# A change to a kernel

A Trainium2 kernel in Tile. Each change is traced through the code before it is run; then its result is given, and at the end why.

## The inputs

From the reference program:

~~~python
D_MODEL = 1024
BATCH = 1
SEQ = 256
DEPTH = 2
HEAD_DIM = 64
HEADS_PER_GROUP = 8
DILATION_GROUPS = ((128, 1), (512, 4), (2048, 16))
N_GROUPS = len(DILATION_GROUPS)
N_ATTN_HEADS = N_GROUPS * HEADS_PER_GROUP
QKV_WIDTH = N_ATTN_HEADS * HEAD_DIM
ATTN_OUT = HEADS_PER_GROUP * HEAD_DIM
CONV_WIDTH = D_MODEL
CONV_K = 3
D_FF = ((8 * D_MODEL // 3) + 127) // 128 * 128
IN_WIDTH = 3 * QKV_WIDTH + 3 * CONV_WIDTH + 2 * D_MODEL
NUM_BUCKETS = 32
MAX_DISTANCE = 2048
BLOCK = 128
N_SUB = 3
EPS = 1e-6
NEG_INF = -1e30
DEPTH_2 = 1
CHUNK = 64
N_HEADS = 16
N_KV_HEADS = 4
WINDOW = 128
WINDOW_CHUNKS = WINDOW // CHUNK
N_BUCKETS = 32
MAX_DISTANCE_2 = 128
LRU_WIDTH = D_MODEL
LRU_BLOCKS = 16
LRU_BLOCK = LRU_WIDTH // LRU_BLOCKS
CONV_WIDTH_2 = 4
LRU_C = 8.0
D_FF_2 = 2816
RMS_EPS = 1e-6
Q_W = N_HEADS * HEAD_DIM
KV_W = N_KV_HEADS * HEAD_DIM
IN_W = Q_W + 2 * KV_W + 2 * LRU_WIDTH
N_BRANCHES = 2
NEG_INF_2 = -1e30
_drawn_inputs = setup_inputs
def setup_inputs(seed=0):
    out = dict(first_inputs(seed))
    for name, value in second_inputs(seed + 1).items():
        if name != "x":
            out[name + "_2"] = value
    return out
def setup_inputs(seed=0):
    import zlib
    import numpy as np
    out = dict(_drawn_inputs(seed))
    spreads = {}
    factors = {'rg_a_b_2': 4.374, 'attn_sinks_2': 8.0, 'ffn2_post_g_2': 3.552}
    for name, (base, spread) in spreads.items():
        noise = np.random.default_rng([zlib.crc32(name.encode()), seed]).standard_normal(out[name].shape)
        drawn = base * np.exp(spread * noise) if base else spread * noise
        out[name] = __import__('jax').numpy.asarray(drawn.astype(out[name].dtype))
    for name, factor in factors.items():
        out[name] = (out[name] * factor).astype(out[name].dtype)
    return out
~~~

## The kernel

This version passes the check below. Parts that the changes do not touch are left out, as marked.

~~~python
from contextlib import ExitStack
import concourse.bass as bass
import concourse.tile as tile
from concourse import mybir
from concourse._compat import with_exitstack
from concourse.masks import make_identity
F32 = mybir.dt.float32
F32R = mybir.dt.float32r
AF = mybir.ActivationFunctionType
ALU = mybir.AluOpType
AX = mybir.AxisListType
D = 1024
S = 256
DFF = 2816
# ... lines 15 to 24 stand in the diff
    ("ada_b", 144), ("norm_g", 48), ("final_g", 8), ("conv_w", 48),
    ("pre0", 8), ("pre1", 8), ("pre2", 8), ("post0", 8), ("post1", 8), ("post2", 8),
    ("conv_w_2", 32), ("conv_b_2", 8), ("rg_a_b", 8), ("rg_x_b", 8), ("lam", 8),
    ("b_gate", 16), ("sinks", 16),
]:
    PCOL[_name] = (_n, _n + _w)
    _n += _w
# ... lines 32 to 42 stand in the diff
        if p < 2:
# ... lines 44 to 86 stand in the diff
    nc = tc.nc
    ctx.enter_context(tc.manual_schedule())
    order = weight_order()
    one = ctx.enter_context(tc.tile_pool(name="one", bufs=1))
    rawp = ctx.enter_context(tc.tile_pool(name="rawp", bufs=NBUF_RAW))
    wp = ctx.enter_context(tc.tile_pool(name="wp", bufs=NBUF_W))
    tp = ctx.enter_context(tc.tile_pool(name="tp", bufs=2))
    dramp = ctx.enter_context(tc.tile_pool(name="dramp", bufs=1, space=bass.MemoryType.DRAM))
    psp = ctx.enter_context(tc.tile_pool(name="psp", bufs=8, space=bass.MemoryType.PSUM))
    uid = [0]
    def name(s):
        uid[0] += 1
        return f"{s}_{uid[0]}"
    def psum(label="x"):
        n = name(f"ps_{label}")
        return psp.tile([128, 512], F32, tag="ps", name=n)
    def temp(tag, cols=S, bufs=2, dt=F32):
        bufs = 6 if tag == "w" else bufs
        return tp.tile([128, cols], dt, tag=tag, name=name(tag), bufs=bufs)
    x = one.tile([128, 8, S], F32, tag="x", name="x")
    prm = one.tile([128, NPAR], F32, tag="prm", name="prm")
    cs = one.tile([128, D], F32, tag="cs", name="cs")
    modr = one.tile([128, 144], F32, tag="modr", name="modr")
    eff = one.tile([128, 144], F32, tag="eff", name="eff")
    ident = one.tile([128, 128], F32, tag="ident", name="ident")
    ones = one.tile([128, 128], F32, tag="ones", name="ones")
    epst = one.tile([128, 1], F32, tag="epst", name="epst")
    a6 = one.tile([128, 8], F32, tag="a6", name="a6")
    pg = one.tile([128, 24], F32, tag="pg", name="pg")
    spc = one.tile([128, 8], F32, tag="spc", name="spc")
    U = [one.tile([128, 3 + S], F32, tag=f"U{i}", name=f"U{i}") for i in range(3)]
    strips = dramp.tile([40, 384], F32, tag="strips", name="strips")
    def P(n, i=None, w=1):
        a, b = PCOL[n]
# ... lines 121 to 127 stand in the diff
    V, A = nc.vector, nc.scalar
    def f32(ap):
        return ap.bitcast(F32)
    def split(hi, lo, src):
        A.activation(hi, src, AF.Copy)
        V.tensor_tensor(lo, src, f32(hi), op=ALU.subtract)
    class Stream:
# ... lines 135 to 139 left out
                t = rawp.tile([128, 2048], F32, tag="raw", name=f"raw{self.dma}")
# ... lines 141 to 143 left out
        def prep(self):
            i = self.done
            src = self.raw[i // 2][:, (i % 2) * 1024:(i % 2 + 1) * 1024]
            key = order[i]
            if key[0] == "a":
# ... lines 149 to 156 stand in the diff
                split(hi, lo, src)
                self.ready[i] = (hi, lo)
            self.done += 1
# ... lines 160 to 187 stand in the diff
        if hooks:
            try:
                next(hooks[0])
            except StopIteration:
                hooks.pop(0)
    def drain_hooks():
        while hooks:
            run_hooks()
    held = {}
    def mm(key, nk, n, src, post=True):
        xh, xl, cols = src
        ps = psum("".join(map(str, key)) + f"n{n}")
        for k in range(nk):
            b = n * nk + k
            kk = key + (b // 8,)
            if b % 8 == 0 or kk not in held:
                held.clear()
                held[kk] = ws.next(kk)
            hi, lo = held[kk]
            w, wl = hi[:, b % 8], lo[:, b % 8]
            nc.tensor.matmul(ps[:, :cols], w, xh[:, k, :cols], start=k == 0, stop=False)
            nc.tensor.matmul(ps[:, :S], w, xl[:, k, :S], start=False, stop=False)
            nc.tensor.matmul(ps[:, :cols], wl, xh[:, k, :cols], start=False, stop=k == nk - 1)
        if post:
            run_hooks()
        return ps
    class Norm:
        pass
    cur = Norm()
    def rstd_of(acc, tag):
        ps = psum()
# ... lines 219 to 223 left out
        V.tensor_tensor(t, r0, r0, op=ALU.mult)
        V.scalar_tensor_tensor(t, t, -0.5, v, op0=ALU.mult, op1=ALU.mult)
        V.scalar_tensor_tensor(r, t, 1.5, r0, op0=ALU.add, op1=ALU.mult)
        return r
    def square_sum(acc, src, n, scale=None):
        if n == 0:
            A.activation(acc, src, AF.Square, **({} if scale is None else {"scale": scale}))
            return
# ... lines 232 to 254 stand in the diff
    def bc(r, n=2):
        return r[:, None, :].to_broadcast([128, n, S])
    def norm_chain():
        c = cur
        h2 = area("D0", 4096, F32R).rearrange("p (j k n) -> p j k n", j=2, n=S)
        c.HH, c.HL = h2[:, 0], h2[:, 1]
        if c.final is None:
            c.rstd = rstd_of(c.acc, "rstd")
        else:
# ... lines 264 to 271 left out
            V.tensor_scalar(v, a2, 1.0 / D, EPS, op0=ALU.mult, op1=ALU.add)
            V.tensor_tensor(t, r0, r0, op=ALU.mult)
            V.scalar_tensor_tensor(t, t, -0.5, v, op0=ALU.mult, op1=ALU.mult)
            V.scalar_tensor_tensor(r2, t, 1.5, r0, op0=ALU.add, op1=ALU.mult)
# ... lines 276 to 322 stand in the diff
            t = blocks(area(tag, n * S, F32R))
            st += [(t, k) for k in range(n)]
        class Act:
            def __init__(self, first):
                self.at = st[first:first + NF]
            def __getitem__(self, idx):
# ... lines 329 to 338 stand in the diff
            y, b = front(put, 2 * f + 1)
            if b is None:
                V.tensor_tensor(a, y, s, op=ALU.mult)
# ... lines 342 to 344 left out
        drain_hooks()
        src = (AH, AL, S)
# ... lines 347 to 355 left out
    def leave_second(gain, nxt):
        st = {}
# ... lines 358 to 390 left out
    def transposes(pairs, dst):
        for c in range(0, len(pairs), 4):
            part = pairs[c:c + 4]
# ... lines 394 to 401 left out
    def spread_sums(rb):
        ps = psum()
        for tb in range(2):
            nc.tensor.transpose(ps[:, tb * 128:(tb + 1) * 128], rb[:, tb].rearrange("p e d -> p (e d)"), ident)
        R = temp("R", S)
        A.activation(R, ps[:, :S], AF.Copy)
        return R
    def finish_heads(po, R, oh, ol):
        o = temp("w")
        pv = po.rearrange("p (tb e t) -> p e tb t", tb=2, e=2)
        for e in range(2):
            h = slice(64 * e, 64 * e + 64)
            V.tensor_tensor(reverse(o[h]), pv[h, e],
                            R[h].rearrange("p (tb t) -> p tb t", tb=2), op=ALU.mult)
# ... lines 416 to 429 stand in the diff
        f2 = area("D2", 3840)
# ... lines 431 to 453 stand in the diff
                ns = 128 * (tb + 1)
                pl = [psum() for _ in range(2 + tb)]
                outs = ([pl[0][:, :256], pl[0][:, 256:], pl[1][:, :256]] if tb == 0 else pl)
                for g in range(3):
                    q = slice(tb * 128, tb * 128 + 128)
                    ph, plo = KP[0][:, g, :, :ns], KP[1][:, g, :, :ns]
# ... lines 460 to 465 left out
                for g in range(3):
                    o = outs[g].rearrange("p (e s) -> p e s", e=2)
                    for e in range(2):
                        V.tensor_tensor_reduce(
# ... lines 470 to 477 stand in the diff
            yield
            transposes([LG1[:, e, g * 256 + b * 128:g * 256 + (b + 1) * 128]
                        for b in range(2) for g in range(3) for e in range(2)], PT1)
            R = spread_sums(rb)
# ... lines 482 to 488 left out
            for i in range(6):
                c = i * 256
# ... lines 491 to 519 stand in the diff
            t = temp("w")
            A.activation(t, pc[:, :S], AF.Copy)
            ph = mm(("in", l), 8, 52 + i, hs)
            V.tensor_tensor(u[:, 3:], ph[:, :S], t, op=ALU.mult)
            y = temp("w")
            w = [P("conv_w", (l * 3 + j) * 8 + i) for j in range(3)]
            V.tensor_scalar(y, u[:, 3:], w[2], None, op0=ALU.mult)
            V.scalar_tensor_tensor(y, u[:, 2:2 + S], w[1], y, op0=ALU.mult, op1=ALU.add)
            V.scalar_tensor_tensor(y, u[:, 1:1 + S], w[0], y, op0=ALU.mult, op1=ALU.add)
# ... lines 529 to 551 stand in the diff
        ps = [psum() for _ in range(2)]
        for half, key in enumerate(keys):
            hi, lo = (w.rearrange("p k n -> p (k n)").rearrange("p (k n) -> p k n", n=256) for w in ws.next(key))
            for b in range(2):
                c = slice(b * 128, b * 128 + 128)
                for k in range(4):
                    kk = half * 4 + k
                    o = ps[b][:, :256]
                    nc.tensor.matmul(o, cur.HH[:, kk, c], hi[:, k], start=kk == 0, stop=False)
                    nc.tensor.matmul(o, cur.HL[:, kk, c], hi[:, k], start=False, stop=False)
                    nc.tensor.matmul(o, cur.HH[:, kk, c], lo[:, k], start=False, stop=kk == 7)
            run_hooks()
# ... lines 564 to 577 stand in the diff
            return (i, 4 + i) if i < 4 else (4 + i, 8 + i)
# ... lines 579 to 596 stand in the diff
                V.tensor_copy(snk[:, e:e + 1], P("sinks", h))
            for tb in range(2):
                ns = 128 * (tb + 1)
                q = slice(tb * 128, tb * 128 + 128)
# ... lines 601 to 609 stand in the diff
                                           ALU.add, ALU.max, mx[:, e:e + 1])
                softmax_rows(lgs[tb], mx[:, :2], snk, tb, rb)
            if i + 2 < 8:
                load_bias(i + 2)
            yield
            yield
            transposes([lgs[0][:, e] for e in range(2)] + [lgs[1][:, e, :128] for e in range(2)], ptz[0])
            transposes([lgs[1][:, e, 128:] for e in range(2)], ptz[1])
            R = spread_sums(rb)
            yield
            po = psum()
            vc = slice(j * 128, j * 128 + 128)
            nc.tensor.matmul(po[:, :256], VV[:, 0, vc], ptz[0][:, :256], start=True, stop=True)
# ... lines 623 to 702 stand in the diff
                V.scalar_tensor_tensor(Rw[:, c], Rw[:, c], 1.0, dt, op0=ALU.add, op1=ALU.mult)
                V.scalar_tensor_tensor(XCt[:, c], Rw[:, c], 1.0, XCt[:, c], op0=ALU.add, op1=ALU.mult)
                yield
            A.activation(XCt, XCt, AF.Sqrt, scale=-1.0)
            A.activation(Gt, Gt, AF.Gelu_apprx_tanh)
            yield
            for m in range(0, 2048, 512):
                c = slice(m, m + 512)
                V.tensor_tensor(Iw[:, c], Iw[:, c], XCt[:, c], op=ALU.mult)
                for i in range(m // S, m // S + 2):
                    b = slice(i * S, i * S + S)
# ... lines 714 to 797 stand in the diff
            mixer1(l, lv)
        else:
            ffn(2 * l + s // 2, lv)
    ffn(4, leave_second(pg[:, 0:8], entries[7]))
# ... lines 802 to 813 left out
def _strips():
    import numpy as np
    onehot = np.zeros((128, 4, 384), np.float32)
    smask = np.zeros((8, 3, 384), np.float32)
# ... lines 818 to 821 left out
        onehot[_bucket_first(np.maximum(rel, 0)), g, i] = 1.0
# ... lines 823 to 825 left out
def pack(inp):
    import numpy as np
    order = weight_order()
# ... lines 829 to 836 left out
    mats = {}
# ... lines 838 to 848 left out
    mats["ao2",] = f["w_attn_out_2"][0][rows]
    for t, key in enumerate(order):
        dst = wts[t // 2, :, t % 2]
        kind = key[0]
# ... lines 853 to 858 stand in the diff
                w, c = f["w_in"][l], (24 + 4 * g + 2 * p) * 128
            else:
                w, c, half = in2, 1280, key[1]
# ... lines 862 to 879 left out
    par = np.zeros((128, NPAR), np.float32)
# ... lines 881 to 894 left out
    tabs = np.zeros((128, 4, 128), np.float32)
# ... lines 896 to 898 left out
    onehot, smask = _strips()
    xT = np.ascontiguousarray(f["x"][0].T.reshape(8, 128, S).transpose(1, 0, 2))
    return [wts.reshape(-1, 128, 2048), xT, np.ascontiguousarray(f["c"]), par, tabs, onehot, smask]
def kernel(**inputs):
# ... lines 903 to 908 left out
    args = [nc.dram_tensor(n, a.shape, F32, kind="ExternalInput").ap() for n, a in zip(names, packed)]
    args.append(nc.dram_tensor("out", (128, 8, S), F32, kind="ExternalOutput").ap())
# ... lines 911 to 915 left out
~~~

## The check

Each version is built for the chip and then run in the instruction-level simulator with its race detector on. The run must end, and the outputs must be finite and agree with the reference within bounds. A version can fail by a data race, a semaphore race, a deadlock, NaN or inf, wrong values, a read of memory that it has not written, or a refusal by the build. The simulator fills memory that was never written with NaN and refuses most reads of bytes that still belong to an earlier tile. Tile gives a tile its slot at its first write; tiles of one tag take their slots in the order in which the code first writes them, while other ready work may be reordered; a deadlock over slots is found when the kernel is built.

## Change 1, to the kernel above

~~~diff
--- before.py
+++ after.py
@@ -15,10 +15,10 @@
 NF = DFF // 128
 EPS = 1e-6
 NEG = -1e30
-NBUF_RAW = 4
+NBUF_RAW = 3
 NBUF_W = 5
 LEAD = NBUF_W - 1
-N_SPECIAL = 6
+N_SPECIAL = 12
 PCOL = {}
 _n = 0
 for _name, _w in [
@@ -32,11 +32,11 @@
 NPAR = _n
 def _ffn_order(i):
     o = []
-    for f in range(NF):
+    for f in range(4 if i == 0 else 0, NF):
         o += [("g", i, f), ("u", i, f)]
     return o + [("d", i, j) for j in range(NF)]
 def _mix1_order(l):
-    o = []
+    o = [("in", l, 60 + i) for i in range(16)]
     for p in range(4):
         o += [("in", l, 12 + 4 * g + p) for g in range(3)]
         o += [("in", l, 4 * g + p) for g in range(3)]
@@ -44,43 +44,45 @@
             o += [("v", l, g, p, half) for g in range(3) for half in range(2)]
     for i in range(8):
         o += [("in", l, 44 + i), ("in", l, 52 + i), ("in", l, 36 + i)]
-    o += [("in", l, 60 + i) for i in range(16)]
+    o += [("ao", l, i) for i in range(4)]
     o += [("co", l, i) for i in range(8)]
-    o += [("ao", l, i) for i in range(4)]
     o += [("wo", l, i) for i in range(8)]
     return o
 def _mix2_order():
-    o = [("in2", 8), ("in2", 9)] + [("in2", i) for i in range(4)]
-    o += [("v2", 0), ("v2", 1)]
-    o += [("in2", i) for i in range(4, 8)]
-    o += [("in2", 12 + i) for i in range(16)]
-    o += [("rg", 0), ("rg", 1)]
-    o += [("gt", i) for i in range(16)]
+    o = [("in2", 12 + i) for i in range(16)]
+    o += [("rg", 0), ("rg", 1), ("in2", 8), ("in2", 9), ("v2", 0), ("v2", 1)]
+    for i in range(8):
+        o += [("in2", i), ("gt", 8 + i)]
+    o += [("gt", i) for i in range(8)]
     o += [("ao2", i) for i in range(8)]
     o += [("lo", i) for i in range(8)]
     o += [("wo2", i) for i in range(8)]
     return o
-def _spread(main, extra, first, last):
-    out, n = [], len(extra)
-    done = 0
+def _start_order():
+    o = []
+    for k in range(8):
+        o += [("a", 0, 8 + k), ("a", 0, k), ("s", k)]
+    return o
+def weight_order():
+    subs = [(l, s) for l in range(2) for s in range(3)]
+    main, ends, extra = [], [], []
+    for i, (l, s) in enumerate(subs):
+        part = _mix1_order(l) if s == 1 else _ffn_order(2 * l + s // 2)
+        ends.append(len(main) + len(part) - (8 if s == 1 else NF))
+        main += part
+        kinds = [(l, s, 2)]
+        if i + 1 < len(subs):
+            kinds += [(*subs[i + 1], 1), (*subs[i + 1], 0)]
+        extra.append([("a", kl, ks * 24 + kind * 8 + j) for kl, ks, kind in kinds for j in range(8)])
+    flat = [(t, end - 6) for part, end in zip(extra, ends) for t in part]
+    at = {}
+    n0, rate = len(extra[0]), (ends[-1] - 30 - ends[0]) / (len(flat) - len(extra[0]))
+    for j, (t, end) in enumerate(flat):
+        pos = 2 + (ends[0] - 8) * j / n0 if j < n0 else ends[0] + (j - n0) * rate
+        at.setdefault(int(min(pos, end)), []).append(t)
+    out = _start_order()
     for i, m in enumerate(main):
-        out.append(m)
-        want = n if i + 1 >= last else max(0, (i + 1 - first) * n // (last - first))
-        while done < min(n, want):
-            out.append(extra[done])
-            done += 1
-    return out + extra[done:]
-def weight_order():
-    def ada(l, sub, kind):
-        return [("a", l, sub * 24 + kind * 8 + i) for i in range(8)]
-    subs = [(l, s) for l in range(2) for s in range(3)]
-    out = ada(0, 0, 1) + ada(0, 0, 0)
-    for i, (l, s) in enumerate(subs):
-        main = _mix1_order(l) if s == 1 else _ffn_order(2 * l + s // 2)
-        extra = ada(l, s, 2)
-        if i + 1 < len(subs):
-            extra += ada(*subs[i + 1], 1) + ada(*subs[i + 1], 0)
-        out += _spread(main, extra, 8, 90 if s == 1 else 42)
+        out += [m] + at.get(i, [])
     return out + _ffn_order(4) + _mix2_order() + _ffn_order(5)
 @with_exitstack
 def tile_two_blocks(ctx: ExitStack, tc: tile.TileContext, wts, xT, cvec, par, tabs, onehot, smask, out):
@@ -121,7 +123,7 @@
         return prm[:, a:b] if i is None else prm[:, a + i:a + i + w]
     def blocks(t, n=S):
         return t.rearrange("p (k n) -> p k n", n=n)
-    AREA = {"D0": 16, "D1": 18, "D2": 16, "D3": 12, "D4": 12, "S0": 8}
+    AREA = {"D0": 16, "D1": 18, "D2": 16, "D3": 12, "D4": 8, "D5": 16, "S0": 8}
     def area(tag, cols, dt=F32):
         assert cols <= AREA[tag] * S
         return one.tile([128, cols], dt, tag=tag, name=name(tag))
@@ -149,8 +151,10 @@
                 col = key[1] * 72 + key[2]
                 V.scalar_tensor_tensor(src, src, 1.0, cs, op0=ALU.mult, op1=ALU.mult,
                                        accum_out=modr[:, col:col + 1])
-                if key[2] % 8 == 7:
-                    self.modulate(key[1], key[2] // 24, key[2] % 24 // 8)
+                if i < START:
+                    self.modulate(0, 0, key[2] // 8, key[2] % 8, 1)
+                elif key[2] % 8 == 7:
+                    self.modulate(key[1], key[2] // 24, key[2] % 24 // 8, 0, 8)
             else:
                 hi = wp.tile([128, 1024], F32R, tag="whi", name=f"whi{i}")
                 lo = wp.tile([128, 1024], F32R, tag="wlo", name=f"wlo{i}")
@@ -160,28 +164,30 @@
             if i % 2 == 1 or self.done == len(order):
                 self.raw.pop(i // 2)
                 self.load()
-        def modulate(self, l, sub, kind):
-            c = l * 72 + sub * 24 + kind * 8
-            e = eff[:, c:c + 8]
-            V.tensor_tensor(e, modr[:, c:c + 8], P("ada_b", c, 8), op=ALU.add)
+        def modulate(self, l, sub, kind, j, w):
+            c = l * 72 + sub * 24 + kind * 8 + j
+            e = eff[:, c:c + w]
+            V.tensor_tensor(e, modr[:, c:c + w], P("ada_b", c, w), op=ALU.add)
             if kind == 1:
-                V.scalar_tensor_tensor(e, e, 1.0, P("norm_g", (l * 3 + sub) * 8, 8), op0=ALU.add, op1=ALU.mult)
+                V.scalar_tensor_tensor(e, e, 1.0, P("norm_g", (l * 3 + sub) * 8 + j, w), op0=ALU.add, op1=ALU.mult)
             if kind == 2 and sub != 1:
                 V.tensor_scalar(e, e, 0.5, None, op0=ALU.mult)
         def next(self, key):
             while order[self.pos][0] == "a":
                 self.pos += 1
             assert order[self.pos] == key, (order[self.pos], key)
-            i, n = self.pos, 0
-            while self.done < len(order) and (self.done <= i or n < LEAD):
+            i = self.pos
+            lead = LEAD if i >= START - 6 else 0
+            while self.done < len(order):
                 j = self.done
                 n = sum(1 for q in range(i + 1, j + 1) if order[q][0] != "a")
-                if j > i and n > LEAD:
+                if j > i and (n > lead or lead == 0):
                     break
                 self.prep()
             self.pos += 1
             hi, lo = self.ready.pop(i)
             return hi.rearrange("p (k n) -> p k n", n=128), lo.rearrange("p (k n) -> p k n", n=128)
+    START = len(_start_order())
     ws = Stream()
     hooks = []
     def run_hooks():
@@ -232,23 +238,30 @@
         sq = temp("w")
         A.activation(sq, src, AF.Square, **({} if scale is None else {"scale": scale}))
         V.tensor_tensor(acc, acc, sq, op=ALU.add)
-    def enter_start(gain, shift, final=None):
+    def enter_start(gain, shift, final=None, by_block=False):
         nonlocal cur
         cur = Norm()
         cur.gain, cur.shift, cur.final = gain, shift, final
+        cur.special = 18 if by_block else N_SPECIAL
         cur.cols = S + 2 if shift is not None else S
         cur.acc = temp("acc", bufs=1)
         if final is not None:
             cur.acc2 = temp("acc2", bufs=1)
         cur.XH = blocks(one.tile([128, 8 * (S + 2)], F32R, tag="XH", name=name("XH")), S + 2)
         cur.XL = blocks(area("S0", 2048, F32R))
-        if shift is not None:
-            V.tensor_copy(cur.XH[:, :, S], shift)
-            V.tensor_tensor(cur.XH[:, :, S + 1], shift, f32(cur.XH[:, :, S]), op=ALU.subtract)
-    def enter_block(n):
+        if shift is not None and not by_block:
+            enter_shift(0, 8)
+    def enter_shift(n, w):
+        sh = cur.shift[:, n:n + w]
+        V.tensor_copy(cur.XH[:, n:n + w, S], sh)
+        V.tensor_tensor(cur.XH[:, n:n + w, S + 1], sh, f32(cur.XH[:, n:n + w, S]), op=ALU.subtract)
+    def enter_block(n, sums=True):
         A.activation(cur.XH[:, n, :S], x[:, n], AF.Copy, scale=cur.gain[:, n:n + 1])
         V.scalar_tensor_tensor(cur.XL[:, n], x[:, n], cur.gain[:, n:n + 1], f32(cur.XH[:, n, :S]),
                                op0=ALU.mult, op1=ALU.subtract)
+        if sums:
+            enter_sums(n)
+    def enter_sums(n):
         square_sum(cur.acc, x[:, n], n)
         if cur.final is not None:
             square_sum(cur.acc2, x[:, n], n, cur.final[:, n:n + 1])
@@ -276,47 +289,86 @@
             c.rstd = temp("rstd", bufs=1)
             V.tensor_tensor(c.rstd, r2, c.rx, op=ALU.mult)
         yield
-        ht = blocks(temp("ht", 4 * S, 1))
-        for n in range(0, 8, 2):
-            t3 = ht[:, n % 4:n % 4 + 2]
-            V.tensor_tensor(t3, x[:, n:n + 2], bc(c.rstd), op=ALU.mult)
+        for n in range(8):
+            z, g = temp("w"), c.gain[:, n:n + 1]
+            V.scalar_tensor_tensor(z, x[:, n], g, c.rstd, op0=ALU.mult, op1=ALU.mult)
             if c.shift is not None:
-                for j in range(2):
-                    V.tensor_scalar(t3[:, j], t3[:, j], c.gain[:, n + j:n + j + 1], c.shift[:, n + j:n + j + 1],
-                                    op0=ALU.mult, op1=ALU.add)
-                split(c.HH[:, n:n + 2], c.HL[:, n:n + 2], t3)
+                sh = c.shift[:, n:n + 1]
+                A.activation(c.HH[:, n], z, AF.Identity, bias=sh)
+                V.scalar_tensor_tensor(c.HL[:, n], z, sh, f32(c.HH[:, n]), op0=ALU.add, op1=ALU.subtract)
             else:
-                for j in range(2):
-                    g = c.gain[:, n + j:n + j + 1]
-                    A.activation(c.HH[:, n + j], t3[:, j], AF.Copy, scale=g)
-                    V.scalar_tensor_tensor(c.HL[:, n + j], t3[:, j], g, f32(c.HH[:, n + j]),
-                                           op0=ALU.mult, op1=ALU.subtract)
+                split(c.HH[:, n], c.HL[:, n], z)
             yield
         if c.final is not None:
-            for n in range(0, 8, 2):
-                V.tensor_tensor(x[:, n:n + 2], x[:, n:n + 2], bc(c.rx), op=ALU.mult)
-                for j in range(2):
-                    V.tensor_scalar(x[:, n + j], x[:, n + j], c.final[:, n + j:n + j + 1], None, op0=ALU.mult)
+            for n in range(8):
+                V.scalar_tensor_tensor(x[:, n], x[:, n], c.final[:, n:n + 1], c.rx, op0=ALU.mult, op1=ALU.mult)
                 yield
     def source(i):
-        if i < N_SPECIAL:
+        if i < cur.special:
             return (cur.XH, cur.XL, cur.cols)
         return (cur.HH, cur.HL, S)
-    def front(ps, i):
-        if i >= N_SPECIAL:
+    def front(ps, i, into=None):
+        if i >= cur.special:
             return ps[:, :S], None
-        y = temp("w")
+        y = temp("w") if into is None else into
         V.tensor_tensor(y, ps[:, :S], cur.rstd, op=ALU.mult)
         if cur.shift is None:
             return y, None
         b = temp("fb", 1, bufs=4)
         V.tensor_reduce(b, ps[:, S:S + 2], axis=AX.X, op=ALU.add)
         return y, b
-    def whole(ps, i):
-        y, b = front(ps, i)
-        if b is not None:
-            A.activation(y, y, AF.Identity, bias=b)
-        return y
+    def constants():
+        c4 = area("D4", 2048)
+        oh = c4[:, :1536].rearrange("p (g n) -> p g n", g=4)
+        tb_ = c4[:, 1536:].rearrange("p (g n) -> p g n", g=4)
+        mk = area("D3", 1152)[:8].rearrange("p (g n) -> p g n", g=3)
+        nc.gpsimd.dma_start(oh, onehot)
+        nc.gpsimd.dma_start(tb_, tabs)
+        nc.gpsimd.dma_start(mk, smask)
+        for g in range(4):
+            ps = psum()
+            nc.tensor.matmul(ps[:, :384], tb_[:, g], oh[:, g], start=True, stop=True)
+            h = 8 if g < 3 else 16
+            st = temp("ht", 2 * S, 1)
+            if g < 3:
+                V.tensor_tensor(st[:h, :384], ps[:h, :384], mk[:, g], op=ALU.add)
+            else:
+                V.tensor_copy(st[:h, :384], ps[:h, :384])
+            nc.gpsimd.dma_start(strips[8 * g:8 * g + h], st[:h, :384])
+        y8, z8, s8, q8 = (temp(f"sp{i}", 8, 1) for i in range(4))
+        V.tensor_scalar(y8, P("lam"), -1.0, None, op0=ALU.mult)
+        V.tensor_tensor(z8, y8, P("lam"), op=ALU.min)
+        A.activation(z8, z8, AF.Exp)
+        V.tensor_scalar(s8, z8, 2.0, None, op0=ALU.add)
+        V.reciprocal(s8, s8)
+        V.tensor_tensor(s8, s8, z8, op=ALU.mult)
+        V.tensor_tensor(q8, s8, s8, op=ALU.mult)
+        V.tensor_scalar(z8, q8, 2.0 / 15, 2.0 / 13, op0=ALU.mult, op1=ALU.add)
+        for k in (11, 9, 7, 5, 3, 1):
+            V.tensor_tensor(z8, z8, q8, op=ALU.mult)
+            V.tensor_scalar(z8, z8, 2.0 / k, None, op0=ALU.add)
+        V.tensor_tensor(z8, z8, s8, op=ALU.mult)
+        V.scalar_tensor_tensor(z8, y8, 0.0, z8, op0=ALU.max, op1=ALU.add)
+        V.tensor_scalar(spc, z8, -4.0, None, op0=ALU.mult)
+        V.tensor_tensor(a6, P("final_g"), P("pre0"), op=ALU.mult)
+        for j, f in enumerate((0.5, 1.0, 0.5)):
+            V.tensor_scalar(pg[:, 8 * j:8 * j + 8], P(f"post{j}"), f, None, op0=ALU.mult)
+    def first_products():
+        for n in range(8):
+            enter_sums(n)
+        chain = norm_chain()
+        next(chain)
+        hooks.append(chain)
+        ps = [psum(f"s{n}") for n in range(8)]
+        for k in range(8):
+            hi, lo = ws.next(("s", k))
+            enter_shift(k, 1)
+            enter_block(k, False)
+            for n in range(8):
+                nc.tensor.matmul(ps[n][:, :S + 2], hi[:, n], cur.XH[:, k], start=k == 0, stop=False)
+                nc.tensor.matmul(ps[n][:, :S], hi[:, n], cur.XL[:, k], start=False, stop=False)
+                nc.tensor.matmul(ps[n][:, :S + 2], lo[:, n], cur.XH[:, k], start=False, stop=k == 7)
+        return ps
     def ffn(i, leave):
         st = []
         for tag, n in (("D1", 18), ("D2", 16), ("D3", 10)):
@@ -329,10 +381,17 @@
                 t, k = self.at[idx[1]]
                 return t[:, k, idx[2]] if len(idx) > 2 else t[:, k]
         AH, AL = Act(0), Act(NF)
-        hooks.append(norm_chain())
+        if i == 0:
+            first = first_products()
+            constants()
+        else:
+            hooks.append(norm_chain())
         for f in range(NF):
-            pgt = mm(("g", i), 8, f, source(2 * f))
-            put = mm(("u", i), 8, f, source(2 * f + 1))
+            if i == 0 and f < 4:
+                pgt, put = first[2 * f:2 * f + 2]
+            else:
+                pgt = mm(("g", i), 8, f, source(2 * f))
+                put = mm(("u", i), 8, f, source(2 * f + 1))
             y, b = front(pgt, 2 * f)
             s, a = temp("w"), temp("w")
             A.activation(s, y, AF.Silu, **({} if b is None else {"bias": b}))
@@ -416,14 +475,22 @@
         split(oh, ol, o)
     def reverse(ap):
         return ap.rearrange("p (b t) -> p b t", b=2)[:, :, ::-1]
-    def toeplitz(dst, head):
-        src = strips[head, 0:1]
-        nc.gpsimd.dma_start(dst, bass.AP(tensor=src.tensor, offset=src.offset, ap=[[1, 128], [1, S]]))
+    def toeplitz(dst, row, groups):
+        src = strips[row, 0:1]
+        step = [[1, 128], [8 * 384, groups], [1, S]] if groups > 1 else [[1, 128], [1, S]]
+        nc.gpsimd.dma_start(dst, bass.AP(tensor=src.tensor, offset=src.offset, ap=step))
     def put_queries(hi, lo, y):
         h3, l3 = (a.rearrange("p (b t) -> p b t", b=2) for a in (hi, lo))
         A.activation(h3, reverse(y), AF.Copy, scale=0.125)
         V.scalar_tensor_tensor(l3, reverse(y), 0.125, f32(h3), op0=ALU.mult, op1=ALU.subtract)
     def mixer1(l, leave):
+        SG = area("D5", 4096).rearrange("p (j k n) -> p j k n", j=2, n=S)
+        hooks.append(norm_chain())
+        for i in range(16):
+            y, b = front(mm(("in", l), 8, 60 + i, source(i)), i)
+            A.activation(SG[:, i // 8, i % 8], y, AF.Sigmoid, **({} if b is None else {"bias": b}))
+        drain_hooks()
+        hs = (cur.HH, cur.HL, S)
         r1 = area("D1", 4608, F32R)
         KP = [r1[:, j * 1536:(j + 1) * 1536].rearrange("p (g e s) -> p g e s", g=3, e=2) for j in range(2)]
         Qv = r1[:, 3072:].rearrange("p (j g s) -> p j g s", j=2, g=3)
@@ -431,23 +498,17 @@
         VV = [f2[:, j * 1536:(j + 1) * 1536].rearrange("p (b g n) -> p b g n", b=2, g=3) for j in range(2)]
         PT0 = f2[:, 3072:]
         f3 = area("D3", 3072)
-        BI = [f3[:, j * 1536:(j + 1) * 1536].rearrange("p (e g s) -> p e g s", e=2, g=3) for j in range(2)]
-        f4 = area("D4", 3072)
-        LG1 = f4[:, :1536].rearrange("p (e n) -> p e n", e=2)
-        PT1 = f4[:, 1536:]
-        keep = {}
+        B = f3[:, :1536].rearrange("p (e g s) -> p e g s", e=2, g=3)
+        LG1 = f3[:, 1536:].rearrange("p (e n) -> p e n", e=2)
+        PT1 = area("D4", 1536)
+        OT = area("S0", 2048, F32R).rearrange("p (j k n) -> p j k n", j=2, k=4)
         for j in range(2):
             nc.gpsimd.memset(f32(KP[j][64:128, :, 0]), 0.0)
             nc.gpsimd.memset(f32(KP[j][0:64, :, 1]), 0.0)
         def load_bias(p):
             for e in range(2):
-                for g in range(3):
-                    toeplitz(BI[p % 2][:, e, g], g * 8 + 2 * p + e)
+                toeplitz(B[:, e], 2 * p + e, 3)
         def attend(p):
-            B = BI[p % 2]
-            if p == 0:
-                keep["OT"] = area("S0", 2048, F32R).rearrange("p (j k n) -> p j k n", j=2, k=4)
-            OT = keep["OT"]
             LG0 = temp("ht", 768, 1).rearrange("p (e n) -> p e n", e=2)
             rb = temp("rb", 256).rearrange("p (b e d) -> p b e d", b=2, e=2)
             for tb in range(2):
@@ -470,8 +531,8 @@
                             lg[:, e, g * ns:(g + 1) * ns], o[:, e], B[:, e, g, S - ns:] if tb == 0 else B[:, e, g],
                             1.0, -3e38 if g == 0 else mx[:, g - 1, e:e + 1], ALU.add, ALU.max, mx[:, g, e:e + 1])
                 softmax_rows(lg, mx[:, 2], None, tb, rb)
-            if p < 2:
-                load_bias(p + 2)
+            if p < 3:
+                load_bias(p + 1)
             yield
             yield
             transposes([LG0[:, e, g * 128:(g + 1) * 128] for g in range(3) for e in range(2)], PT0)
@@ -491,29 +552,21 @@
                 nc.tensor.matmul(po[:, 256:], vt[:, i // 3, i % 3, vc], PT1[:, c:c + 256], start=i == 0, stop=i == 5)
             finish_heads(po, R, OT[:, 0, p], OT[:, 1, p])
         load_bias(0)
-        load_bias(1)
-        hooks.append(norm_chain())
-        cnt = 0
         for p in range(4):
             for g in range(3):
-                y = whole(mm(("in", l), 8, 12 + 4 * g + p, source(cnt)), cnt)
-                cnt += 1
+                y = mm(("in", l), 8, 12 + 4 * g + p, hs)[:, :S]
                 for e in range(2):
                     h = slice(64 * e, 64 * e + 64)
                     A.activation(KP[0][h, g, e], y[h], AF.Copy)
                     V.tensor_tensor(KP[1][h, g, e], y[h], f32(KP[0][h, g, e]), op=ALU.subtract)
             for g in range(3):
-                y = whole(mm(("in", l), 8, 4 * g + p, source(cnt)), cnt)
-                cnt += 1
+                y = mm(("in", l), 8, 4 * g + p, hs)[:, :S]
                 put_queries(Qv[:, 0, g], Qv[:, 1, g], y)
             if p < 2:
-                assert cnt >= N_SPECIAL
                 for g in range(3):
                     direct_v([("v", l, g, p, half) for half in range(2)], [VV[p][:, b, g] for b in range(2)])
-                    cnt += 2
             drain_hooks()
             hooks.append(attend(p))
-        hs = (cur.HH, cur.HL, S)
         for i in range(8):
             u = U[i % 3]
             pc = mm(("in", l), 8, 44 + i, hs)
@@ -529,23 +582,18 @@
             pb = mm(("in", l), 8, 36 + i, hs)
             V.tensor_tensor(y, pb[:, :S], y, op=ALU.mult)
             if i == 0:
-                drain_hooks()
                 Z = area("D1", 4096, F32R).rearrange("p (j k n) -> p j k n", j=2, n=S)
             split(Z[:, 0, i], Z[:, 1, i], y)
-        OT = keep["OT"]
-        SG = area("D2", 4096).rearrange("p (j k n) -> p j k n", j=2, n=S)
-        for i in range(16):
-            ps = mm(("in", l), 8, 60 + i, hs)
-            A.activation(SG[:, i // 8, i % 8], ps[:, :S], AF.Sigmoid)
+        drain_hooks()
+        for i in range(8):
+            ps = mm(("ao", l), 4, i, (OT[:, 0], OT[:, 1], S))
+            V.tensor_tensor(SG[:, 1, i], ps[:, :S], SG[:, 1, i], op=ALU.mult)
+        M = area("D0", 4096, F32R).rearrange("p (j k n) -> p j k n", j=2, n=S)
         for i in range(8):
             ps = mm(("co", l), 8, i, (Z[:, 0], Z[:, 1], S))
             V.tensor_tensor(SG[:, 0, i], ps[:, :S], SG[:, 0, i], op=ALU.mult)
-        M = area("D0", 4096, F32R).rearrange("p (j k n) -> p j k n", j=2, n=S)
-        for i in range(8):
-            ps = mm(("ao", l), 4, i, (OT[:, 0], OT[:, 1], S))
-            V.tensor_tensor(SG[:, 1, i], ps[:, :S], SG[:, 1, i], op=ALU.mult)
-            V.tensor_tensor(SG[:, 1, i], SG[:, 1, i], SG[:, 0, i], op=ALU.add)
-            split(M[:, 0, i], M[:, 1, i], SG[:, 1, i])
+            V.tensor_tensor(SG[:, 0, i], SG[:, 0, i], SG[:, 1, i], op=ALU.add)
+            split(M[:, 0, i], M[:, 1, i], SG[:, 0, i])
         for i in range(8):
             leave(i, mm(("wo", l), 8, i, (M[:, 0], M[:, 1], S)))
     def direct_v(keys, dst):
@@ -564,14 +612,54 @@
         A.activation(dst[0], ps[0][:, :256], AF.Copy)
         V.tensor_copy(dst[1], ps[1][:, :256])
     def mixer2(leave):
-        Q = area("D1", 4096, F32R).rearrange("p (j k n) -> p j k n", j=2, n=S)
-        KP = area("D4", 2048, F32R).rearrange("p (j b e s) -> p j b e s", j=2, b=2, e=2)
+        xg = area("D5", 4096)
+        XCt, Gt = xg[:, :2048], xg[:, 2048:]
+        XC, G = blocks(XCt), blocks(Gt)
+        XCR = area("D1", 4096, F32R).rearrange("p (j k n) -> p j k n", j=2, n=S)
+        hooks.append(norm_chain())
+        for i in range(8):
+            u = U[i % 3]
+            y, _ = front(mm(("in2",), 8, 12 + i, source(i)), i, u[:, 3:])
+            y = XC[:, i]
+            V.tensor_scalar(y, u[:, 0:S], P("conv_w_2", i), P("conv_b_2", i), op0=ALU.mult, op1=ALU.add)
+            for j in range(1, 4):
+                V.scalar_tensor_tensor(y, u[:, j:j + S], P("conv_w_2", j * 8 + i), y, op0=ALU.mult, op1=ALU.add)
+            split(XCR[:, 0, i], XCR[:, 1, i], y)
+        for i in range(8):
+            ps = mm(("in2",), 8, 20 + i, source(8 + i))
+            if 8 + i < cur.special:
+                front(ps, 8 + i, G[:, i])
+            else:
+                A.activation(G[:, i], ps[:, :S], AF.Copy)
+        drain_hooks()
+        hs = (cur.HH, cur.HL, S)
         f2 = area("D2", 4096)
-        VV = f2[:, :512].rearrange("p (b n) -> p b n", b=2)
-        BI = [f2[:, 512 + 512 * j:1024 + 512 * j].rearrange("p (e s) -> p e s", e=2) for j in range(2)]
-        LGZ = [f2[:, 1536 + 768 * j:1536 + 768 * (j + 1)] for j in range(2)]
-        ptz = f2[:, 3072:3584], f2[:, 3584:3840]
-        keep = {}
+        Rw, Iw = f2[:, :2048], f2[:, 2048:]
+        R, I = blocks(Rw), blocks(Iw)
+        for j in range(2):
+            hi, lo = ws.next(("rg", j))
+            for q in range(4):
+                i = j * 4 + q
+                ps = psum("rg")
+                for z in range(2):
+                    o = ps[:, z * S:(z + 1) * S]
+                    nc.tensor.matmul(o, hi[:, 2 * q + z], XCR[:, 0, i], start=True, stop=False)
+                    nc.tensor.matmul(o, hi[:, 2 * q + z], XCR[:, 1, i], start=False, stop=False)
+                    nc.tensor.matmul(o, lo[:, 2 * q + z], XCR[:, 0, i], start=False, stop=True)
+                A.activation(R[:, i], ps[:, :S], AF.Sigmoid, bias=P("rg_a_b", i))
+                A.activation(I[:, i], ps[:, S:], AF.Sigmoid, bias=P("rg_x_b", i))
+                A.activation(R[:, i], R[:, i], AF.Tanh, scale=spc[:, i:i + 1])
+        r1 = area("D1", 3584, F32R)
+        KP = r1[:, :2048].rearrange("p (j b e s) -> p j b e s", j=2, b=2, e=2)
+        QR = [r1[:, 2048 + 512 * j:2560 + 512 * j].rearrange("p (j s) -> p j s", j=2) for j in range(3)]
+        f3 = area("D3", 3072)
+        VV = f3[:, :512].rearrange("p (b n) -> p b n", b=2)
+        BI = [f3[:, 512 + 512 * j:1024 + 512 * j].rearrange("p (e s) -> p e s", e=2) for j in range(2)]
+        LG = f3[:, 1536:2304]
+        lgs = (LG[:, :256].rearrange("p (e s) -> p e s", e=2), LG[:, 256:].rearrange("p (e s) -> p e s", e=2))
+        ptz = f3[:, 2304:2816], f3[:, 2816:3072]
+        OH = blocks(area("S0", 2048, F32R))
+        OL = blocks(one.tile([128, 2048], F32R, tag="XH", name=name("OL")))
         nc.gpsimd.memset(f32(KP[64:128, :, :, 0]), 0.0)
         nc.gpsimd.memset(f32(KP[0:64, :, :, 1]), 0.0)
         def heads(i):
@@ -579,18 +667,13 @@
         def load_bias(i):
             b = BI[i % 2]
             for e, h in enumerate(heads(i)):
-                toeplitz(b[:, e], 24 + h)
+                toeplitz(b[:, e], 24 + h, 1)
             nc.gpsimd.memset(b[64:128, :, 192:256], NEG)
             nc.gpsimd.memset(b[0:64, :, 0:64], NEG)
         def attend(i):
             B = BI[i % 2]
             j = i // 4
-            if i == 0:
-                keep["OH"] = blocks(area("S0", 2048, F32R))
-                keep["OL"] = blocks(one.tile([128, 2048], F32R, tag="XH", name=name("OL")))
-            OH, OL = keep["OH"], keep["OL"]
-            lgz = LGZ[i % 2]
-            lgs = (lgz[:, :256].rearrange("p (e s) -> p e s", e=2), lgz[:, 256:].rearrange("p (e s) -> p e s", e=2))
+            Q = QR[i % 3]
             rb = temp("rb", 256).rearrange("p (b e d) -> p b e d", b=2, e=2)
             snk = temp("snk", 2, 3)
             for e, h in enumerate(heads(i)):
@@ -601,9 +684,9 @@
                 ps = psum()
                 o = ps[:, :2 * ns].rearrange("p (e s) -> p e s", e=2)
                 ph, plo = KP[:, 0, j, :, :ns], KP[:, 1, j, :, :ns]
-                nc.tensor.matmul(o, Q[:, 0, i, q], ph, start=True, stop=False)
-                nc.tensor.matmul(o, Q[:, 1, i, q], ph, start=False, stop=False)
-                nc.tensor.matmul(o, Q[:, 0, i, q], plo, start=False, stop=True)
+                nc.tensor.matmul(o, Q[:, 0, q], ph, start=True, stop=False)
+                nc.tensor.matmul(o, Q[:, 1, q], ph, start=False, stop=False)
+                nc.tensor.matmul(o, Q[:, 0, q], plo, start=False, stop=True)
                 mx = temp("mx", 6, 3)
                 for e in range(2):
                     V.tensor_tensor_reduce(lgs[tb][:, e], o[:, e], B[:, e, S - ns:], 1.0, snk[:, e:e + 1],
@@ -623,80 +706,21 @@
             nc.tensor.matmul(po[:, 256:], VV[:, 0, vc], ptz[0][:, 256:], start=True, stop=False)
             nc.tensor.matmul(po[:, 256:], VV[:, 1, vc], ptz[1], start=False, stop=True)
             finish_heads(po, R, OH[:, i], OL[:, i])
-        def attend_all():
-            live, i = [], 0
-            while live or i < 8:
-                if i < 8 and len(live) < 2:
-                    live.append(attend(i))
-                    i += 1
-                for g in list(live):
-                    try:
-                        next(g)
-                    except StopIteration:
-                        live.remove(g)
-                yield
         for i in range(2):
             load_bias(i)
-        hooks.append(norm_chain())
         for c in range(2):
-            y = whole(mm(("in2",), 8, 8 + c, source(c)), c)
+            y = mm(("in2",), 8, 8 + c, hs)[:, :S]
             for e in range(2):
                 h = slice(64 * e, 64 * e + 64)
                 A.activation(KP[h, 0, c, e], y[h], AF.Copy)
                 V.tensor_tensor(KP[h, 1, c, e], y[h], f32(KP[h, 0, c, e]), op=ALU.subtract)
-        def queries(i, cnt):
-            y = whole(mm(("in2",), 8, i, source(cnt)), cnt)
-            put_queries(Q[:, 0, i], Q[:, 1, i], y)
-        for i in range(4):
-            queries(i, 2 + i)
-        assert N_SPECIAL <= 6
-        drain_hooks()
         direct_v([("v2", 0), ("v2", 1)], [VV[:, b] for b in range(2)])
-        hooks.append(attend_all())
-        hs = (cur.HH, cur.HL, S)
-        XCt = area("D3", 2048)
-        XC = blocks(XCt)
-        for i in range(4, 8):
-            queries(i, 99)
-        for i in range(8):
-            u = U[i % 3]
-            ps = mm(("in2",), 8, 12 + i, hs)
-            A.activation(u[:, 3:], ps[:, :S], AF.Copy)
-            y = XC[:, i]
-            V.tensor_scalar(y, u[:, 0:S], P("conv_w_2", i), P("conv_b_2", i), op0=ALU.mult, op1=ALU.add)
-            for j in range(1, 4):
-                V.scalar_tensor_tensor(y, u[:, j:j + S], P("conv_w_2", j * 8 + i), y, op0=ALU.mult, op1=ALU.add)
-        drain_hooks()
-        Gt = area("D4", 2048)
-        G = blocks(Gt)
-        XCR = area("D1", 4096, F32R).rearrange("p (j k n) -> p j k n", j=2, n=S)
-        for i in range(8):
-            ps = mm(("in2",), 8, 20 + i, hs)
-            A.activation(G[:, i], ps[:, :S], AF.Copy)
-            if i % 2 == 0:
-                split(XCR[:, 0, i:i + 2], XCR[:, 1, i:i + 2], XC[:, i:i + 2])
-        f2 = area("D2", 4096)
-        Rw, Iw = f2[:, :2048], f2[:, 2048:]
-        R, I = blocks(Rw), blocks(Iw)
-        for j in range(2):
-            hi, lo = ws.next(("rg", j))
-            for q in range(4):
-                i = j * 4 + q
-                ps = psum()
-                for z in range(2):
-                    o = ps[:, z * S:(z + 1) * S]
-                    nc.tensor.matmul(o, hi[:, 2 * q + z], XCR[:, 0, i], start=True, stop=False)
-                    nc.tensor.matmul(o, hi[:, 2 * q + z], XCR[:, 1, i], start=False, stop=False)
-                    nc.tensor.matmul(o, lo[:, 2 * q + z], XCR[:, 0, i], start=False, stop=True)
-                A.activation(R[:, i], ps[:, :S], AF.Sigmoid, bias=P("rg_a_b", i))
-                A.activation(I[:, i], ps[:, S:], AF.Sigmoid, bias=P("rg_x_b", i))
-                A.activation(R[:, i], R[:, i], AF.Tanh, scale=spc[:, i:i + 1])
         def recurrence():
             for m in range(0, 2048, 512):
                 c = slice(m, m + 512)
                 V.tensor_tensor(Iw[:, c], Iw[:, c], XCt[:, c], op=ALU.mult)
                 dt = temp("ht", 2 * S, 1)
-                V.tensor_scalar(dt, Rw[:, c], -1.0, 1.0, op0=ALU.mult, op1=ALU.add)
+                A.activation(dt, Rw[:, c], AF.Identity, bias=ones[:, :1], scale=-1.0)
                 V.reciprocal(dt, dt)
                 yield
                 V.scalar_tensor_tensor(XCt[:, c], Rw[:, c], 2.0, dt, op0=ALU.mult, op1=ALU.mult)
@@ -714,84 +738,69 @@
                     V.tensor_tensor_scan(XCt[:, b], Rw[:, b], Iw[:, b], 0.0, op0=ALU.mult, op1=ALU.add)
                 V.tensor_tensor(XCt[:, c], XCt[:, c], Gt[:, c], op=ALU.mult)
                 yield
-        hooks.append(recurrence())
-        SG = area("D1", 4096).rearrange("p (j k n) -> p j k n", j=2, n=S)
-        for i in range(16):
+        hb = temp("hb", 16, 1)
+        V.tensor_scalar(hb, P("b_gate"), 0.5, None, op0=ALU.mult)
+        side = recurrence()
+        T1 = blocks(area("D4", 2048))
+        live = []
+        def both():
+            while True:
+                for g in list(live):
+                    if next(g, 0) == 0:
+                        live.remove(g)
+                next(side, None)
+                yield
+        hooks.append(both())
+        for i in range(8):
+            q = QR[i % 3]
+            put_queries(q[:, 0], q[:, 1], mm(("in2",), 8, i, hs)[:, :S])
+            live.append(attend(i))
+            ps = mm(("gt",), 8, 8 + i, hs)
+            A.activation(T1[:, i], ps[:, :S], AF.Tanh, bias=hb[:, 8 + i:9 + i], scale=0.5)
+        while live:
+            run_hooks()
+        T0 = None
+        for i in range(8):
             ps = mm(("gt",), 8, i, hs)
-            A.activation(SG[:, i // 8, i % 8], ps[:, :S], AF.Sigmoid, bias=P("b_gate", i))
-        drain_hooks()
-        Y = area("D0", 4096, F32R).rearrange("p (j k n) -> p j k n", j=2, n=S)
-        OH, OL = keep["OH"], keep["OL"]
+            if i == 0:
+                for _ in side:
+                    pass
+                hooks.clear()
+                T0 = blocks(area("D2", 2048))
+            A.activation(T0[:, i], ps[:, :S], AF.Tanh, bias=hb[:, i:i + 1], scale=0.5)
+        Y = area("D1", 4096, F32R).rearrange("p (j k n) -> p j k n", j=2, n=S)
         for i in range(8):
             ps = mm(("ao2",), 8, i, (OH, OL, S))
-            V.tensor_tensor(SG[:, 1, i], ps[:, :S], SG[:, 1, i], op=ALU.mult)
+            V.scalar_tensor_tensor(T1[:, i], T1[:, i], 1.0, ps[:, :S], op0=ALU.add, op1=ALU.mult)
             if i % 2 == 0:
                 split(Y[:, 0, i:i + 2], Y[:, 1, i:i + 2], XC[:, i:i + 2])
-        M = area("D2", 4096, F32R).rearrange("p (j k n) -> p j k n", j=2, n=S)
+        M = area("D0", 4096, F32R).rearrange("p (j k n) -> p j k n", j=2, n=S)
         for i in range(8):
             ps = mm(("lo",), 8, i, (Y[:, 0], Y[:, 1], S))
-            V.tensor_tensor(SG[:, 0, i], ps[:, :S], SG[:, 0, i], op=ALU.mult)
-            V.tensor_tensor(SG[:, 0, i], SG[:, 0, i], SG[:, 1, i], op=ALU.add)
-            split(M[:, 0, i], M[:, 1, i], SG[:, 0, i])
+            V.scalar_tensor_tensor(T0[:, i], T0[:, i], 1.0, ps[:, :S], op0=ALU.add, op1=ALU.mult)
+            V.tensor_tensor(T0[:, i], T0[:, i], T1[:, i], op=ALU.add)
+            A.activation(M[:, 0, i], T0[:, i], AF.Copy, scale=0.5)
+            V.scalar_tensor_tensor(M[:, 1, i], T0[:, i], 0.5, f32(M[:, 0, i]), op0=ALU.mult, op1=ALU.subtract)
         for i in range(8):
             leave(i, mm(("wo2",), 8, i, (M[:, 0], M[:, 1], S)))
-    nc.scalar.dma_start(prm, par)
-    nc.scalar.dma_start(cs, cvec.to_broadcast([128, D]))
+    nc.sync.dma_start(cs, cvec.to_broadcast([128, D]))
+    nc.sync.dma_start(prm, par)
     for _ in range(NBUF_RAW):
         ws.load()
     nc.scalar.dma_start(x, xT)
     nc.gpsimd.memset(ones, 1.0)
     nc.gpsimd.memset(epst, EPS)
+    A.activation(cs, cs, AF.Silu)
     make_identity(nc, ident)
     for u in U:
         nc.gpsimd.memset(u[:, :3], 0.0)
-    A.activation(cs, cs, AF.Silu)
-    c4 = area("D4", 2048)
-    oh = c4[:, :1536].rearrange("p (g n) -> p g n", g=4)
-    tb_ = c4[:, 1536:].rearrange("p (g n) -> p g n", g=4)
-    mk = area("D3", 1152)[:8].rearrange("p (g n) -> p g n", g=3)
-    nc.gpsimd.dma_start(oh, onehot)
-    nc.gpsimd.dma_start(tb_, tabs)
-    nc.gpsimd.dma_start(mk, smask)
-    for g in range(4):
-        ps = psum()
-        nc.tensor.matmul(ps[:, :384], tb_[:, g], oh[:, g], start=True, stop=True)
-        h = 8 if g < 3 else 16
-        st = temp("ht", 2 * S, 1)
-        if g < 3:
-            V.tensor_tensor(st[:h, :384], ps[:h, :384], mk[:, g], op=ALU.add)
-        else:
-            V.tensor_copy(st[:h, :384], ps[:h, :384])
-        nc.gpsimd.dma_start(strips[8 * g:8 * g + h], st[:h, :384])
-    y8, z8, s8, q8 = (temp(f"sp{i}", 8, 1) for i in range(4))
-    V.tensor_scalar(y8, P("lam"), -1.0, None, op0=ALU.mult)
-    V.tensor_tensor(z8, y8, P("lam"), op=ALU.min)
-    A.activation(z8, z8, AF.Exp)
-    V.tensor_scalar(s8, z8, 2.0, None, op0=ALU.add)
-    V.reciprocal(s8, s8)
-    V.tensor_tensor(s8, s8, z8, op=ALU.mult)
-    V.tensor_tensor(q8, s8, s8, op=ALU.mult)
-    V.tensor_scalar(z8, q8, 2.0 / 15, 2.0 / 13, op0=ALU.mult, op1=ALU.add)
-    for k in (11, 9, 7, 5, 3, 1):
-        V.tensor_tensor(z8, z8, q8, op=ALU.mult)
-        V.tensor_scalar(z8, z8, 2.0 / k, None, op0=ALU.add)
-    V.tensor_tensor(z8, z8, s8, op=ALU.mult)
-    V.scalar_tensor_tensor(z8, y8, 0.0, z8, op0=ALU.max, op1=ALU.add)
-    V.tensor_scalar(spc, z8, -4.0, None, op0=ALU.mult)
-    V.tensor_tensor(a6, P("final_g"), P("pre0"), op=ALU.mult)
-    for j, f in enumerate((0.5, 1.0, 0.5)):
-        V.tensor_scalar(pg[:, 8 * j:8 * j + 8], P(f"post{j}"), f, None, op0=ALU.mult)
     def col(l, s, kind):
         c = l * 72 + s * 24 + kind * 8
         return eff[:, c:c + 8]
-    for _ in range(16):
-        ws.prep()
     subs = [(l, s) for l in range(2) for s in range(3)]
     entries = [(col(l, s, 1), col(l, s, 0)) for l, s in subs]
     entries += [(a6, None, P("final_g")), (P("pre1"), None), (P("pre2"), None), None]
-    enter_start(*entries[0])
-    for n in range(8):
-        enter_block(n)
+    enter_start(*entries[0], by_block=True)
     for i, (l, s) in enumerate(subs):
         lv = leave_first(col(l, s, 2), entries[i + 1])
         if s == 1:
@@ -853,6 +862,10 @@
         if kind == "a":
             _, l, j = key
             dst[:] = f["ada_w"][l][:, j * 128:(j + 1) * 128].T
+        elif kind == "s":
+            k = slice(key[1] * 128, key[1] * 128 + 128)
+            for q in range(8):
+                dst[:, q * 128:(q + 1) * 128] = mats["gu"[q % 2], 0][k, q // 2 * 128:q // 2 * 128 + 128]
         elif kind in ("v", "v2"):
             if kind == "v":
                 _, l, g, p, half = key
~~~

### Trace

1. Hunks in order.
- `NBUF_RAW` 4→3, `N_SPECIAL` 6→12.
- Weight order rewritten: an `("s", k)` start, gates first in mixer1, extras spread through `at`.
- Areas: D4 12→8, new D5 of 16.
- `modulate` takes a column and a width. `next` gets a variable lead.
- `enter_shift`/`enter_sums` are split off; `norm_chain` works per block with "w" temps; `whole` goes.
- `constants()` and `first_products()` are called in `ffn(0)`.
- `toeplitz` takes groups.
- mixer1: SG to D5, one bias buffer, `drain_hooks` moved, ao before co.
- mixer2: conv first, QR ring of three, one LG buffer, tanh gates, `both()`.
- Prologue: DMA queues; packing of "s".

2. Weight order. `_start_order` gives a(8+k), a(k), s(k), so `START` is 24. `next(("s",0))` has i=2 and lead 0: it prepares 0, 1, 2 and breaks at j=3. k=1 prepares 3 to 5. At k=6, i=20 ≥ 18 gives lead 4: tiles 20, 23 and three of main, five in all, equal to `NBUF_W`. Item 8+k has kind 1, j=k, so gain k and shift k are in `eff` before `enter_shift(k, 1)` and `enter_block(k, False)`. `_ffn_order(0)` drops four g/u pairs, eight tiles, which the eight "s" tiles replace. Packing puts `"gu"[q % 2]`, block `q // 2`, at column group q; `first[2 * f:2 * f + 2]` reads g then u. How `mats` is filled is left out.

3. Are the "a" items in time? `min(pos, end)` never decreases along `flat`, and `end - 6` lies before the first wo or d tile, so each group of eight is complete when `key[2] % 8 == 7` and ahead of that sub-layer's leave. Mixer1 calls run 60.., K, Q, v, conv, ao, co, wo, as listed. Mixer2 calls run in2 12..27, rg, in2 8 and 9, v2, in2 i with gt 8+i, gt 0..7, ao2, lo, wo2, as listed. No assert fires.

4. Norm hooks. Could `source(12)` read HH early? One hook step runs per `mm`: step 1 gives rstd, steps 2 to 9 the eight blocks. After twelve `mm` calls HH is full. In `ffn(0)` rstd is made in `first_products`; the `mm` calls at indices 8 to 17 give ten steps, and `cur.special` is 18. HH is written before index 18.

5. PSUM, eight slots of tag "ps". `rstd_of` takes and frees one. `ps = [psum(f"s{n}") for n in range(8)]` then fills all eight through k=7. Next, `constants()` writes a ninth: `nc.tensor.matmul(ps[:, :384], tb_[:, g], oh[:, g], ...)`. The first release needs `V.tensor_tensor(y, ps[:, :S], cur.rstd, ...)` of `front(first[0])`, which comes later in the code than constants' `V.tensor_tensor(st[:h, :384], ps[:h, :384], mk[:, g], ...)`. Kept strictly in program order on Vector, that is a cycle: the ninth matmul waits for front, and front stands behind a reader of the ninth tile.
Does the stated model close it? Other ready work may be reordered. `front(first[0])` needs only finished products, rstd, a "w" tile and an "fb" tile. `constants` uses only tags "ht", "sp*" and "ps" in those pools, so no tag order holds front back. Front can go first, release a slot, and the ninth tile proceeds. The order of first writes within "ps" is kept. What `tc.manual_schedule()` does to reordering is not printed, so this remains a real risk.

6. `constants` areas. `mk` in D3 is written after the Act tile for D3 was named, but the Act tile's first write is AL block 12, at f=12. The slot goes by first write, so `mk` is first and its last read is at g=2. D4's `c4` is 2048 columns, exactly its 8 blocks.

7. Space: areas +12 KiB, raw −8 KiB, "ht" 1024→768 columns −1 KiB, so about +3 KiB. Several temps are in left-out lines, so the total cannot be formed.

8. mixer1. Strip rows: `2 * p + e` with step `8 * 384` over three groups reaches rows 8g+2p+e, last column 127+255=382 < 384. B is now single: `load_bias(p + 1)` is traced after attend(p)'s reads of B, and Tile orders that overwrite. Z takes D1 at conv i=0 before the drain; three `mm` calls have by then stepped attend(3), whose KP and Qv reads stand before its printed first `yield` (lines 460–465 are left out). Later steps read PT0, PT1 and V data. OT in S0 is written after XL's last reader, index 11, and read after `drain_hooks`. M in D0 follows all `hs` reads.

9. mixer2 ring, by hand. attend(0) starts at gt 8 (logits, softmax), second step at in2 1, third at gt 9 (transposes), fourth at in2 2. attend(1)'s first step also falls at gt 9 and writes the same `lgs`. `for g in list(live)` visits attend(0) first, so the transposes read before the overwrite. `ptz` is written at gt 9, read at in2 2, rewritten at gt 10. QR[i % 3] is read only in step one. At i=7, `while live: run_hooks()` finishes the tail. `next(g, 0) == 0` is true only on exhaustion, since yields give None.

10. Remaining mixer2 areas. XCR in D1 is read by rg before r1 takes D1; Y takes D1 after `live` empties. T0 takes D2 only after `for _ in side` ends. `dt` spans a yield on the one "ht" slot, and no printed attend line of mixer2 uses "ht". XCt and Gt stay in D5 until Y is split.

11. Values and operands. Sigmoid is 0.5(1+tanh(z/2)): `hb` is half the bias, scale 0.5, and the common 0.5 is applied to M in both halves. `bias=ones[:, :1], scale=-1.0` gives 1−Rw. The new `scalar_tensor_tensor` forms take at most one PSUM tensor each, within the limit the Trainium skill's PSUM page sets for VectorE. `front(..., u[:, 3:])` fills U for i<8<12, and columns 0 to 2 were memset.

12. Weighing. Data order, buffers and arithmetic close. The riskiest new access is constants' ninth PSUM tile while eight products wait; it is closed only by the freedom to run `front(first[0])` ahead. If program order were enforced there, the build would report a slot deadlock; an overfull SBUF ranks behind. The forecast is a pass, with deadlock as the chief alternative.

Verdict before the run: it passes the check (chance of passing: 62 in 100).

### Result

The version deadlocked.

~~~text
DeadlockException: Deadlock detected!
Tile raw18_618 (needed by I-619, InstDMACopy from kernel.py::143) is waiting for a slot of tag 'raw' of pool 'rawp' (bufs=3); all of that tag's slots are held by raw15_428, raw16_435, raw17_470.
Tile ps_x_30_505 (needed by I-506, InstMatmult from kernel.py::330) is waiting for a slot of tag 'ps' of pool 'psp' (bufs=8); all of that tag's slots are held by ps_s0_20_148, ps_s1_21_149, ps_s2_22_150, ps_s3_23_151, ps_s4_24_152, ps_s5_25_153, ps_s6_26_154, ps_s7_27_155.
If the tiles on a line above must be live at the same time, raise bufs= for their tag or give some of them another tag.
  line 924, in kernel: with tile.TileContext(nc) as tc:
~~~

## Trying a fix

Step 5 found it: ps_x_30_505 is the ninth "ps" tile, wanted by I-506 in `constants()` while ps_s0 to ps_s7 fill bufs=8. raw15's last preps trail that block, so raw18_618 waits too. A repair must trace `constants()` after the `front` reads, keeping the early products.

~~~diff
--- before.py
+++ after.py
@@ -384,8 +384,9 @@
         if i == 0:
             first = first_products()
-            constants()
         else:
             hooks.append(norm_chain())
         for f in range(NF):
+            if i == 0 and f == 4:
+                constants()
             if i == 0 and f < 4:
                 pgt, put = first[2 * f:2 * f + 2]
~~~

At f=4 all eight products have been read by `front` earlier in program order, so the constants get slots, and the preps of items 30 and 31 that free raw15 can follow. `mk` in D3 still precedes the Act write at f=12, and D4 is free. No tile is added. The risk is a second fault hidden behind this one: the SBUF total, or the rewritten mixers. A pass is more likely than not. Chance of passing: 73 in 100.

The patched version passed the check.

The pass confirms that the cycle over "ps" was the fault and that the wait for a "raw" slot went with it. It was not run on a chip. The patch cures the fault: the order of the eight early products stands, and nothing is switched off. It gives up only the early place of `constants()`, now traced after the pairs f = 0 to 3. The forecast's "must trace `constants()` after the `front` reads" was too strict: placed before `first_products()`, it would not meet the eight held tiles either. That place was not tried. The D3 order, which the forecast weighed, was not tested alone.

## Why change 1 failed

The deciding rule: where an engine keeps the order of the code, a tile's first write must not need a slot whose release stands on that engine behind readers of that tile. The message gives the held slots and the code gives the order of the reads; that Vector kept this order under `tc.manual_schedule()` is inferred, since the call's effect is not printed. Before the change the table products stood in the prologue, where no other tile of that tag was held and, in the code, each one is read before the next is written.

On a chip. The build stops while the instructions are being ordered, so no program exists and nothing reaches a chip.

The trace in hindsight. Step 5 went wrong. It counted eight held slots and wrote out the exact cycle, then closed it with "Front can go first, release a slot, and the ninth tile proceeds." The printed line `ctx.enter_context(tc.manual_schedule())` pointed the other way. The step named that call, said its effect was not printed, and still let the favourable reading decide.

Step 12 named the right tile and the right failure, but ranked it below a pass. Its "Data order, buffers and arithmetic close" is false for the buffers, since the "ps" slots do not close. No step followed the raw stream past this point, so the message's line on the tag 'raw' went unforeseen. The "overfull SBUF" also named in step 12 is not a fault: the patched version leaves the sizes alone and builds.

The counts in steps 2 and 6 hold on recount.

To carry over. When a change keeps as many PSUM tiles of one tag live as the pool has `bufs`, look at any further tile of that tag that the code writes before the last use of the first one to be released. Neither its write nor anything that waits for it may stand, on an engine that keeps the order of the code, ahead of work that the release needs. In a kernel under `tc.manual_schedule()`, do not count on a later release on the same engine being moved ahead.
